# A change to a kernel

A Trainium2 kernel in Tile. Each change is traced through the code before it is run; then its result is given, and at the end why.

## The inputs

From the reference program:

~~~python
D_MODEL = 1024
BATCH = 1
SEQ = 512
DEPTH = 1
GRID_W = 64
CTX_LEN = 256
D_MIX = D_MODEL
HEAD_DIM = 64
RW_W = D_MIX // 4
RW_H = RW_W // HEAD_DIM
RW_DH = HEAD_DIM
RW_LW = 64
RW_LA = 64
RW_LG = 128
NA_W = D_MIX // 2
NA_H = NA_W // HEAD_DIM
NA_KR = 8
NA_KC = 16
SC_W = D_MIX - RW_W - NA_W
SC_K = 3
PEER_H = 8
PEER_NKEYS = 128
PEER_N = PEER_NKEYS * PEER_NKEYS
PEER_DQ = 256
PEER_TOPK = 16
PEER_CHUNK = 128
NORM_EPS = 1e-6
GN_EPS = 64e-5
NEG_INF = -1e30
IN_SPLITS = (RW_W, RW_W, RW_W, 2 * RW_LW, 2 * RW_LA, RW_LG, NA_W, NA_W, NA_W, SC_W, SC_W, SC_W)
D_IN = sum(IN_SPLITS)
DEPTH_2 = 2
MEM_LEN = 256
ROPE_THETA = 10000.0
BLOCK = 128
SWA_HEADS = 8
SWA_KV_HEADS = 2
SWA_WINDOW = 128
MLA_HEADS = 8
MLA_Q_RANK = 384
MLA_KV_RANK = 256
MLA_NOPE_DIM = 64
MLA_ROPE_DIM = 32
MLA_V_DIM = 64
A_Q = SWA_HEADS * HEAD_DIM
A_KV = SWA_KV_HEADS * HEAD_DIM
EVEN_IN = A_Q + 2 * A_KV + MLA_Q_RANK + MLA_KV_RANK + MLA_ROPE_DIM
DIL_HEADS = D_MODEL // HEAD_DIM
X_HEADS = 4
def setup_inputs(seed=0):
    out = dict(first_inputs(seed))
    for name, value in second_inputs(seed + 1).items():
        if name != "x":
            out[name + "_2"] = value
    return out
def setup_inputs(seed=0):
    import zlib
    import numpy as np
    out = dict(_drawn_inputs(seed))
    spreads = {}
    factors = {'norm1_g': 6.08,
     'norm2_g': 8.0,
     'rw_w_up': 8.0,
     'rw_a0': 8.0,
     'rw_a_up': 2.726,
     'rw_k_k': 8.0,
     'rw_k_a': 8.0,
     'rw_lnx_g': 8.0,
     'na_rpb': 8.0,
     'l0_mix_norm_2': 8.0,
     'l0_sinks_2': 8.0,
     'l0_q_norm_2': 8.0,
     'l0_kv_norm_2': 8.0,
     'l0_x_norm_2': 8.0,
     'l0_mem_norm_2': 8.0,
     'l0_ffn_norm_2': 6.38,
     'l1_mix_norm_2': 8.0,
     'l1_x_norm_2': 8.0,
     'l1_mem_norm_2': 8.0,
     'l1_ffn_norm_2': 19.692,
     'final_norm_2': 7.886}
    for name, (base, spread) in spreads.items():
        noise = np.random.default_rng([zlib.crc32(name.encode()), seed]).standard_normal(out[name].shape)
        drawn = base * np.exp(spread * noise) if base else spread * noise
        out[name] = jnp.asarray(drawn.astype(out[name].dtype))
    for name, factor in factors.items():
        out[name] = (out[name] * factor).astype(out[name].dtype)
    return out
~~~

## The kernel

This version passes the check below. Parts that the changes do not touch are left out, as marked.

~~~python
import math
from contextlib import ExitStack
import numpy as np
import concourse.bass as bass
from concourse import mybir
F32 = mybir.dt.float32
F32R = mybir.dt.float32r
I32 = mybir.dt.int32
AF = mybir.ActivationFunctionType
ALU = mybir.AluOpType
P = 128
S = 512
D = 1024
KD = 8
EPS = 1e-6
NEG = -1e30
FFN_T = 22
class Em:
    def __init__(self, nc, tc, es, ins):
        self.nc, self.tc, self.ins = nc, tc, ins
        self.es = es
        self.cp = es.enter_context(tc.tile_pool(name="cp", bufs=1))
        self.wp = es.enter_context(tc.tile_pool(name="wp", bufs=1))
# ... lines 24 to 29 stand in the diff
    def psum(self, tag, shape=(P, 512)):
        bufs = {"mm": 2, "s": 2, "t": 2, "o": 2}[tag]
        return self.ps.tile(list(shape), F32, tag=tag, bufs=bufs, name=self.name("ps" + tag))
    def const(self, name, ap, shape, dt=F32, pool=None):
        t = (pool or self.cp).tile(list(shape), dt, tag=name, name=name)
        self.nc.sync.dma_start(out=t, in_=ap)
        return t
    def alloc_x(self):
        xp = self.es.enter_context(self.tc.tile_pool(name="xp", bufs=1, side="right"))
        self.x = xp.tile([P, KD, S], F32, name="x")
        return self.x
    def split(self, hi, lo, src, scale=None, eng=None):
        nc = self.nc
        if scale is None:
            nc.scalar.copy(hi, src)
            (eng or nc.vector).tensor_tensor(out=lo, in0=src, in1=hi.bitcast(F32), op=ALU.subtract)
        else:
            nc.scalar.activation(out=hi, in_=src, func=AF.Copy, scale=scale)
            nc.vector.scalar_tensor_tensor(out=lo, in0=src, scalar=scale, in1=hi.bitcast(F32),
                                           op0=ALU.mult, op1=ALU.subtract)
    def load_w(self, src, w, eng=None):
        nc = self.nc
        raw = self.wp.tile([P, 1024], F32, tag="wraw", bufs=3, name=self.name("wraw"))
        hi = self.wp.tile([P, 1024], F32R, tag="whi", bufs=2, name=self.name("whi"))
        lo = self.wp.tile([P, 1024], F32R, tag="wlo", bufs=2, name=self.name("wlo"))
        nc.sync.dma_start(out=raw[:, :w], in_=src)
        self.split(hi[:, :w], lo[:, :w], raw[:, :w], eng=eng)
        return hi, lo
    def mm3(self, out, whi, wlo, hhi, hlo, first, last):
        nc = self.nc
        nc.tensor.matmul(out, whi, hhi, start=first, stop=False)
        nc.tensor.matmul(out, whi, hlo, start=False, stop=False)
        nc.tensor.matmul(out, wlo, hhi, start=False, stop=last)
    def linear_g(self, wd, tiles, kd, hh, hl, evac, N=S, group=1, lo_eng=None, tags=("mm",)):
        for i, n in enumerate(tiles):
            hi, lo = self.load_w(wd[n], group * kd * P, lo_eng)
            for g in range(group):
                acc = self.psum(tags[(i * group + g) % len(tags)])
# ... lines 68 to 77 stand in the diff
    def sum_squares(self, x, kd, T, scale=None, parts=None, single=False):
        nc = self.nc
        if MERGE and not single and kd > 2:
            acc = parts[0] if parts else self.wp.tile([P, S], F32, tag="ssq0", bufs=1, name=self.name("ssq"))[:, :T]
            for k in range(kd):
                xk = x[k] if isinstance(x, list) else x[:, k, :]
                sc = 1.0 if scale is None else scale[:, k:k + 1]
                if k == 0:
                    nc.scalar.activation(out=acc, in_=xk, func=AF.Square, scale=sc)
                    continue
                sq = self.wp.tile([P, S], F32, tag="sq", bufs=2, name=self.name("sq"))
                nc.scalar.activation(out=sq[:, :T], in_=xk, func=AF.Square, scale=sc)
                eng = nc.vector if k >= kd - MERGE else nc.gpsimd
                eng.tensor_tensor(out=acc, in0=acc, in1=sq[:, :T], op=ALU.add)
            return [acc]
        h = (kd + 1) // 2
        if parts is None:
            parts = [self.wp.tile([P, S], F32, tag=f"ssq{j}", bufs=1, name=self.name("ssq"))[:, :T] for j in range(2)]
        for k in range(kd):
            j = 0 if k < h else 1
            eng = (nc.gpsimd, nc.vector)[j]
            xk = x[k] if isinstance(x, list) else x[:, k, :]
            sc = 1.0 if scale is None else scale[:, k:k + 1]
            if k in (0, h):
                nc.scalar.activation(out=parts[j], in_=xk, func=AF.Square, scale=sc)
                continue
            sq = self.wp.tile([P, S], F32, tag="sq", bufs=2, name=self.name("sq"))
            nc.scalar.activation(out=sq[:, :T], in_=xk, func=AF.Square, scale=sc)
            if single and k == kd - 1:
                return parts + [sq[:, :T]]
# ... lines 108 to 115 left out
    def rstd(self, ssq, n, T, rs_bc, rs_tok, want_psum=False):
        nc = self.nc
        nb = T // P
# ... lines 119 to 122 left out
        for parts in (ssq[:2], ssq[2:]):
# ... lines 124 to 126 left out
            for b in range(nb):
# ... lines 128 to 130 left out
            if first is None and len(ssq) > 2:
                first = tmp[:, 3, :nb]
                nc.vector.tensor_scalar(out=first, in0=st[:, :nb], scalar1=1.0 / n, scalar2=EPS, op0=ALU.mult, op1=ALU.add)
        self.rsqrt(rs_tok[:, :nb], st[:, :nb], 1.0 / n, EPS, tmp, first)
        if rs_bc is not None or want_psum:
            pb = self.psum("t")
            for b in range(nb):
# ... lines 138 to 161 left out
    def softmax_pv_g(self, s, nk, bias, scale, vs, dv, out, sink=None):
# ... lines 163 to 178 left out
        nb = nk // P
        for b in range(nb):
# ... lines 181 to 189 left out
        for b in range(nb):
            nc.tensor.matmul(o[:, :dv], pts[:, b * P:(b + 1) * P], vs[b], start=(b == 0), stop=(b == nb - 1))
        nc.vector.tensor_scalar(out=out, in0=o[:, :dv], scalar1=st[:, 3:4], scalar2=None, op0=ALU.mult)
        yield
    def pair_unit(self, score, nk, bias, scale, vs, o, sinks=None, halves=True):
# ... lines 195 to 223 left out
        nb = nk // P
        pts = wp.tile([P, 2, 512], F32, tag="pts", bufs=2, name=self.name("pts"))
        pt = None
        for hd in range(2):
# ... lines 228 to 230 left out
            for j in range(nb):
# ... lines 232 to 234 left out
            dst = pts[:, :, :nk] if one else pts[:, hd:hd + 1, :nk]
            self.rr += 1
            if self.rr % 2:
                nc.scalar.copy(dst, pv)
            else:
                nc.vector.tensor_copy(dst, pv)
        yield
        for j in range(nb):
            for hd in range(2):
                nc.tensor.matmul(o[64 * hd:64 * hd + 64, :], vs[hd][j], pts[:, hd, j * P:(j + 1) * P], start=(j == 0),
                                 stop=(j == nb - 1))
# ... lines 246 to 257 left out
    def to_token(self, feat, nb, dst, tag="t"):
        nc = self.nc
        pt = self.psum(tag)
        for b in range(nb):
            nc.tensor.transpose(pt[:, b * P:(b + 1) * P], feat[:, b * P:(b + 1) * P], self.ident)
        nc.scalar.copy(dst, pt[:, :nb * P].rearrange("p (b f) -> p b f", f=P))
MERGE = 2
class Filler:
# ... lines 266 to 268 left out
    def run(self, n):
        self.due += n
        while self.due >= 1 and self.gens:
            if next(self.gens[0], "end") == "end":
                self.gens.pop(0)
            else:
                self.due -= 1
    def finish(self):
        while self.gens:
            self.due = 0.0
            self.run(1)
def weave(units, fill, n, flight=3):
    live, units = [], iter(units)
    while True:
        if len(live) < flight:
            u = next(units, None)
            if u is not None:
                live.append(u)
# ... lines 287 to 299 left out
    with em.tc.tile_pool(name=em.name("rope"), bufs=1) as rp:
# ... lines 301 to 331 left out
def double_norm(em, bp, x, g, gn):
# ... lines 333 to 354 left out
    for src, dst in ((r[:, 2, :], rsb), (r[:, 0, :], r1)):
# ... lines 356 to 358 left out
        nc.vector.tensor_copy(dst, pb)
# ... lines 360 to 368 left out
        em.nc.vector.tensor_tensor(out=x[:, i, :], in0=x[:, i, :], in1=ps, op=ALU.add)
# ... lines 370 to 374 left out
def rope_evac(em, ps, dst, rsb, r64):
# ... lines 376 to 381 left out
    nc.gpsimd.tensor_tensor(out=dst, in0=z, in1=r64[0], op=ALU.mult)
    nc.vector.tensor_tensor(out=zs, in0=zs, in1=r64[1], op=ALU.mult)
    nc.vector.tensor_tensor(out=dst, in0=dst, in1=zs, op=ALU.add)
# ... lines 385 to 391 left out
        em.norm(x, KD, S, V[f"l{l}_mix_norm"], hh, hl, rsb)
    with tc.tile_pool(name=em.name("ap"), bufs=1) as ap:
        em.ap = ap
        if l == 0:
            even(em, ap, x, hh, hl, rsb, r64, r32, V)
        else:
            odd(em, ap, x, hh, hl, rsb, r64)
def out_half(em, wd, half, oh, ol, x):
    for n in range(8):
        hi, lo = em.load_w(wd[n, :, half * 512:half * 512 + 512], 512)
        acc = em.psum("mm")
        for k in range(4):
            c = slice(k * P, (k + 1) * P)
            em.mm3(acc, hi[:, c], lo[:, c], oh[:, k, :], ol[:, k, :], k == 0, k == 3)
            if k < 3:
                yield
        add_resid(em, x)(n, acc)
        yield
def run_all(gen):
    for _ in gen:
        pass
def odd(em, ap, x, hh, hl, rsb, r64):
    nc, ins = em.nc, em.ins
    w = ins["l1_w_qkv"]
    def project(hp, t):
        q, k = (ap.tile([P, S], F32, tag=n, bufs=2, name=em.name(n)) for n in ("q", "k"))
        vf = ap.tile([P, S], F32, tag="vf", bufs=2, name=em.name("vf"))
        vt = ap.tile([P, 4, P], F32, tag="vt", bufs=2, name=em.name("vt"))
        t[hp] = (q, k, vt)
        yield from em.linear_g(w, [hp], KD, hh, hl, lambda i, ps: rope_evac(em, ps, q, rsb, r64))
# ... lines 422 to 428 stand in the diff
        rows = (slice(0, 64), slice(64, 128))
        def score(hd, s):
            nc.tensor.matmul(s, q[rows[hd], qb * P:(qb + 1) * P], k[rows[hd], :nk], start=True, stop=True)
        yield from em.pair_unit(score, nk, [(em.dilb[:, (3 - qb) * P:], nk)], 0.125,
                                [[vt[:, b, rows[hd]] for b in range(qb + 1)] for hd in range(2)], o[:, qb * P:(qb + 1) * P])
        if qb == 3:
# ... lines 435 to 440 stand in the diff
            oh, ol = hl_tiles(em, ap, 4, S, "o")
        if hp < 7:
            fill.gens.insert(0, project(hp + 1, t))
        o = em.psum("o")
        q, k, vt = t.pop(hp)
        weave((unit(hp, qb, o, q, k, vt, oh, ol) for qb in range(4)), fill, ODDFILL)
# ... lines 447 to 452 stand in the diff
ODDFILL = 1.7
SWAFILL = 0.6
MLAFILL = 0.8
XFILL = 0.6
def even(em, ap, x, hh, hl, rsb, r64, r32, V):
    nc, ins = em.nc, em.ins
    w = ins["l0_w_in"]
    rows = (slice(0, 64), slice(64, 128))
    def rot():
        return ap.tile([P, S], F32, tag="rot", bufs=8, name=em.name("rot"))
    lat = [rot() for _ in range(5)]
    em.linear(w, [6, 7, 8, 9, 10], KD, hh, hl,
              lambda i, ps: nc.vector.tensor_tensor(out=lat[i], in0=ps, in1=rsb, op=ALU.mult), tags=("mm", "s", "o"))
    qh, ql = hl_tiles(em, ap, 3, S, "cqn")
    kh, kl = hl_tiles(em, ap, 2, S, "ckn")
    rsq = ap.tile([P, S], F32, tag="rsq", name="rsq")
    rsk = ap.tile([P, S], F32, tag="rsk", name="rsk")
    def rope32(z):
        t = ap.tile([P, S], F32, tag="rt", bufs=1, name=em.name("rt"))
        nc.vector.tensor_tensor(out=t[64:96], in0=z[96:128], in1=r32[1][96:128], op=ALU.mult)
        nc.gpsimd.tensor_tensor(out=z[64:96], in0=z[64:96], in1=r32[0][64:96], op=ALU.mult)
        nc.vector.tensor_tensor(out=z[64:96], in0=z[64:96], in1=t[64:96], op=ALU.add)
    kr = ap.tile([P, S], F32, tag="kr", name="kr")
    def ev_kr(i, ps):
        nc.vector.tensor_tensor(out=kr, in0=ps, in1=rsb, op=ALU.mult)
        rope32(kr)
    k = ap.tile([P, S], F32, tag="ka", name="ka")
    em.linear(w, [4], KD, hh, hl, lambda i, ps: rope_evac(em, ps, k, rsb, r64))
# ... lines 481 to 487 stand in the diff
    def swa_q(hp):
        q = t[hp] = ap.tile([P, S], F32, tag="q", bufs=2, name=em.name("q"))
        yield from em.linear_g(w, [hp], KD, hh, hl, lambda i, ps: rope_evac(em, ps, q, rsb, r64))
    def swa(hp, qb, o, q, oh, ol):
        lo = max(qb - 1, 0)
        nk = (qb + 1 - lo) * P
        def score(hd, s):
            nc.tensor.matmul(s, q[rows[hd], qb * P:(qb + 1) * P], k[rows[hd], lo * P:(qb + 1) * P], start=True, stop=True)
        yield from em.pair_unit(score, nk, [(em.swab[:, 256 - nk:], nk)], 0.125,
                                [[va[:, b, rows[hd]] for b in range(lo, qb + 1)] for hd in range(2)],
                                o[:, qb * P:(qb + 1) * P], sinks=[em.nsink[:, 4 * hd + hp:4 * hd + hp + 1] for hd in range(2)])
        if qb == 3:
            em.split(oh[:, hp, :], ol[:, hp, :], o)
    def mla_qkv(hp):
        ks = [rot() for _ in range(2)]
        qs = [rot() for _ in range(2)]
        vf = ap.tile([P, S], F32, tag="vf", bufs=2, name=em.name("vf"))
        vt = ap.tile([P, 4, P], F32, tag="vt", bufs=2, name=em.name("vt"))
        t[hp] = (qs, ks, vt)
        def ev_q(i, ps):
            nc.vector.tensor_tensor(out=qs[i], in0=ps, in1=rsq, op=ALU.mult)
            rope32(qs[i])
        def ev_kv(i, ps):
            if i == 0:
                for j in range(2):
                    nc.vector.tensor_tensor(out=ks[j][0:64], in0=ps[rows[j]], in1=rsk[rows[j]], op=ALU.mult)
# ... lines 514 to 520 stand in the diff
        nk = (qb + 1) * P
        def score(hd, s):
            nc.tensor.matmul(s, qs[hd][0:96, qb * P:(qb + 1) * P], ks[hd][0:96, :nk], start=True, stop=True)
        yield from em.pair_unit(score, nk, [(em.causb[:, (3 - qb) * P:], nk)], 96 ** -0.5,
                                [[vt[:, b, rows[hd]] for b in range(qb + 1)] for hd in range(2)], o[:, qb * P:(qb + 1) * P], halves=False)
        if qb == 3:
            em.split(oh[:, hp, :], ol[:, hp, :], o)
    run_all(swa_q(0))
    oh, ol = hl_tiles(em, ap, 4, S, "o")
    for hp in range(4):
        fill = Filler([swa_q(hp + 1)] if hp < 3 else [em.linear_g(w, [11], KD, hh, hl, ev_kr), mla_qkv(0)])
        o = em.psum("o")
# ... lines 533 to 538 stand in the diff
        fill = Filler([mla_qkv(hp + 1)] if hp < 3 else [])
        fill.gens.append(late)
        o = em.psum("o")
# ... lines 542 to 547 stand in the diff
    nc, tc, ins = em.nc, em.tc, em.ins
    hh, hl = hl_tiles(em, bp, KD, S, "h")
    rsb = make_rs(em, bp)
    with tc.tile_pool(name=em.name("xp"), bufs=1) as ap:
        em.ap = ap
        kt = ap.tile([P, 4, 256], F32, tag="xk", name=em.name("xk"))
        vt = ap.tile([P, 4, 2, P], F32, tag="xv", name=em.name("xv"))
        nc.sync.dma_start(out=kt, in_=em.dram["mk"][l])
        nc.sync.dma_start(out=vt, in_=em.dram["mv"][l])
        em.norm(x, KD, S, V[f"l{l}_x_norm"], hh, hl, rsb)
        oh, ol = hl_tiles(em, ap, 4, S, "o")
        t = {}
        def query(h):
            q = t[h] = ap.tile([P, S], F32, tag="q", bufs=2, name=em.name("q"))
            yield from em.linear_g(ins[f"l{l}_w_xq"], [h], KD, hh, hl,
                                   lambda i, ps: nc.vector.tensor_tensor(out=q, in0=ps, in1=rsb, op=ALU.mult))
        def unit(h, qb, q, ot):
            yield from em.attend_g([(q[:, qb * P:(qb + 1) * P], kt[:, h, :])], 256, None, P ** -0.5,
                                   [vt[:, h, b, :] for b in range(2)], P, ot[:, qb, :])
            if qb == 3:
                em.to_feature(ot, oh[:, h, :], ol[:, h, :])
        run_all(query(0))
        for h in range(4):
            fill = Filler([query(h + 1)] if h < 3 else [])
            ot = ap.tile([P, 4, P], F32, tag="ot", bufs=2, name=em.name("ot"))
            q = t.pop(h)
            weave((unit(h, qb, q, ot) for qb in range(4)), fill, XFILL)
            fill.finish()
        em.linear(ins[f"l{l}_w_xo"], range(8), 4, oh, ol, add_resid(em, x))
def ffn(em, bp, x, V, l):
# ... lines 578 to 581 left out
    with tc.tile_pool(name=em.name("fp"), bufs=1) as ap:
        HT = FFN_T // 2
        for half in range(2):
# ... lines 585 to 599 left out
            for n in range(8):
                acc = em.psum("mm")
# ... lines 602 to 610 left out
    em.nc.vector.tensor_scalar(out=t, in0=t, scalar1=m[:, 1], scalar2=m[:, 0], op0=ALU.mult, op1=ALU.add)
    em.split(hi, lo, t)
def ada_tile(em, g, n, c, dst):
    nc = em.nc
    w = em.wp.tile([P, 1024], F32, tag="wraw", bufs=3, name=em.name("adaw"))
    nc.sync.dma_start(out=w, in_=em.ins["ada_wt"][(g - 2) * 8 + n])
    b = em.adab[:, g * 8 + n:g * 8 + n + 1]
    if ADAENG[n] == "V":
        nc.vector.tensor_tensor_reduce(out=w, in0=w, in1=c, scale=1.0, scalar=b, op0=ALU.mult, op1=ALU.add, accum_out=dst[:, g, n:n + 1])
    else:
        nc.gpsimd.tensor_tensor(out=w, in0=w, in1=c, op=ALU.mult)
        nc.scalar.activation(out=w, in_=w, func=AF.Copy, accum_out=dst[:, g, n:n + 1])
        nc.vector.tensor_tensor(out=dst[:, g, n:n + 1], in0=dst[:, g, n:n + 1], in1=b, op=ALU.add)
ADAENG = "VVVVVVVV"
def ada_rest(em, cb, mod):
    for g in (2, 3, 4, 5):
        for n in range(8):
            ada_tile(em, g, n, cb, mod)
            yield
def mem_kv(em, pool, mt, rsm, V, l, hl, tiles):
    nc = em.nc
    kdst, vdst = em.dram["mk"][l], em.dram["mv"][l]
    if l not in hl:
        mh, ml = hl[l] = hl_tiles(em, pool, KD, 256, "m")
        g = V[f"l{l}_mem_norm"]
        for k in range(KD):
            em.split(mh[:, k, :], ml[:, k, :], mt[:, k, :], scale=g[:, k:k + 1])
    mh, ml = hl[l]
    for i in tiles:
        def evac(_, ps):
            z = pool.tile([P, 256], F32, tag="mz", bufs=2, name=em.name("mz"))
            nc.vector.tensor_tensor(out=z, in0=ps, in1=rsm[:, :256], op=ALU.mult)
            if i < 4:
# ... lines 644 to 651 stand in the diff
    mod = em.mod = em.cp.tile([P, 6, KD], F32, name="mod")
    with ExitStack() as es, ExitStack() as eh, ExitStack() as ec:
        op_ = es.enter_context(tc.tile_pool(name="m_out", bufs=1))
        yc = op_.tile([P, 2, S], F32, name="yconv")
        yr = op_.tile([P, 2, S], F32, name="yrw")
        cb = op_.tile([P, D], F32, name="cb")
        hp_ = eh.enter_context(tc.tile_pool(name="m_h", bufs=1, side="right"))
        hh, hl = hl_tiles(em, hp_, KD, S, "h")
        cp_ = ec.enter_context(tc.tile_pool(name="m_c", bufs=1, side="right"))
        ch, cl = hl_tiles(em, cp_, KD, 256, "c")
        with tc.tile_pool(name="m_x", bufs=1) as xp:
            cs = xp.tile([P, KD, 2], F32, name="cs")
            nc.sync.dma_start(out=cs.rearrange("p a b -> p (a b)"), in_=ins["ccol"])
            xt = xp.tile([P, KD, S], F32, name="xt")
            ct = xp.tile([P, KD, 256], F32, name="ct")
            for k in range(0, KD, 2):
                nc.sync.dma_start(out=xt[:, k:k + 2, :].rearrange("p a b -> p (a b)"), in_=ins["x"][:, k * S:(k + 2) * S])
            rs = [xp.tile([P, S], F32, name=f"rs{j}") for j in range(2)]
            ths = xp.tile([P, KD, 2], F32, name="ths")
            em.silu(cs, ths)
            em.rstd(em.sum_squares(xt, KD, S), D, S, rs[0], None)
            for k in range(KD):
                nc.gpsimd.tensor_tensor(out=xt[:, k, :], in0=xt[:, k, :], in1=rs[0], op=ALU.mult)
            pa = em.psum("o", (P, KD, 2, 2))
            m = xp.tile([P, KD, 2, 2], F32, name="m01")
            ab = em.adab.rearrange("p (g n) -> p g n", n=8)
            for k2 in range(0, KD, 2):
                w = xp.tile([P, KD, 512], F32, tag="adaw", bufs=3, name=em.name("adaw"))
                for c in range(0, KD, 4):
                    nc.sync.dma_start(out=w[:, c:c + 4, :], in_=ins["ada_pe"][k2 // 2, :, c:c + 4, :])
# ... lines 682 to 686 left out
                row = xp.tile([2, 512], F32, tag="adarow", bufs=2, name=em.name("adarow"))
                nc.scalar.copy(row, acc)
                for k in range(k2, k2 + 2):
                    for g in range(2):
                        a = (2 * (k - k2) + g) * P
                        nc.tensor.matmul(pa[:, k, g, :], row[:, a:a + P], em.ident[0:2, 0:2], start=True, stop=True)
                    nc.vector.tensor_tensor(out=m[:, k], in0=pa[:, k], in1=ab[:, 0:2, k:k + 1].to_broadcast([P, 2, 2]), op=ALU.add)
                    nc.vector.tensor_scalar(out=m[:, k, 1, :], in0=m[:, k, 1, :], scalar1=1.0, scalar2=V["norm1_g"][:, k:k + 1],
                                            op0=ALU.add, op1=ALU.mult)
                    scaled_split(em, xt[:, k, :], m[:, k, :, 0:1], hh[:, k, :], hl[:, k, :])
                if k2 == 4:
                    em.rstd(em.sum_squares(ct, KD, 256), D, 256, rs[1], None)
                    for q in range(KD):
                        nc.gpsimd.tensor_tensor(out=ct[:, q, :], in0=ct[:, q, :], in1=rs[1][:, :256], op=ALU.mult)
                    first_w = em.load_w(ins["w_in"][6], KD * P)
            late_consts()
            for k in range(KD):
                scaled_split(em, ct[:, k, :], m[:, k, :, 1:2], ch[:, k, :], cl[:, k, :])
            nc.sync.dma_start(out=cb, in_=ins["c"].partition_broadcast(P))
            em.silu(cb, em.wp.tile([P, D], F32, tag="wraw", bufs=3, name="cth"))
        with tc.tile_pool(name="m_rw", bufs=1) as rw:
            first_proj(em, rw, hh, hl, ch, cl, yc, yr, V, ec.close, ada_rest(em, cb, mod), first_w)
        eh.close()
        neighbourhood(em, yc, yr, V)
def both_g(em, n, hh, hl, ch, cl, ev_l, ev_c, w=None):
    hi, lo = w or em.load_w(em.ins["w_in"][n], KD * P)
    for (N, h, l, ev) in ((S, hh, hl, ev_l), (256, ch, cl, ev_c)):
        if ev is None:
            continue
        acc = em.psum("mm")
# ... lines 717 to 722 stand in the diff
        yield
def both(em, *a, **b):
    for _ in both_g(em, *a, **b):
        pass
def first_proj(em, rw, hh, hl, ch, cl, yc, yr, V, ctx_done, ada, first_w):
    nc, tc, ins = em.nc, em.tc, em.ins
    A = dict(hh=hh, hl=hl, ch=ch, cl=cl)
    CT = slice(0, 256)
    LT = slice(256, 768)
    r = rw.tile([P, 2, S], F32, name="r")
    k = rw.tile([P, 2, NT], F32, name="k")
    vtok = rw.tile([P, 6, 256], F32, name="vtok")
    kk = rw.tile([P, 2, NT], F32, name="kk")
    lw = rw.tile([P, NT], F32, name="lw")
    la = rw.tile([P, NT], F32, name="la")
    def cp(dst):
        return lambda ps: nc.scalar.copy(dst, ps)
    both(em, 6, ev_l=lambda ps: nc.scalar.activation(out=lw[:, LT], in_=ps, func=AF.Tanh),
         ev_c=lambda ps: nc.scalar.activation(out=lw[:, CT], in_=ps, func=AF.Tanh), w=first_w, **A)
    rope_tables(em, ins["pos"], em.misc, 2)
    both(em, 7, ev_l=cp(la[:, LT]), ev_c=cp(la[:, CT]), **A)
    for f in range(2):
        both(em, 2 + f, ev_l=cp(k[:, f, LT]), ev_c=cp(k[:, f, CT]), **A)
    def unit_kk(f):
        nc.vector.tensor_scalar(out=kk[:, f, :], in0=k[:, f, :], scalar1=V["rw_k_k"][:, f:f + 1], scalar2=None, op0=ALU.mult)
        for a in range(0, NT, 384):
            sq = em.wp.tile([P, S], F32, tag="sq", bufs=2, name=em.name("kksq"))
            nc.scalar.activation(out=sq[:, :384], in_=kk[:, f, a:a + 384], func=AF.Square)
            yield
            bc = [None]
            yield from head_rsqrt(em, rw, sq, 3, 1.0, 1e-12, bc, 0)
            nc.vector.tensor_tensor(out=kk[:, f, a:a + 384], in0=kk[:, f, a:a + 384], in1=bc[0][:, :384], op=ALU.mult)
            yield
    def value(f):
        vcx, vlt = zst()[:, :256], zst()
        yield from both_g(em, 4 + f, ev_l=cp(vlt), ev_c=cp(vcx), **A)
        nc.scalar.dma_start(out=em.dram["vr"][f], in_=vlt)
        for a, nb, src in ((0, 2, vcx), (2, 4, vlt)):
            pt = em.psum("t")
            for c in range(nb):
                nc.tensor.transpose(pt[:, c * P:(c + 1) * P], src[:, c * P:(c + 1) * P], em.ident)
            nc.scalar.copy(vtok[:, a:a + nb, f * P:(f + 1) * P], pt[:, :nb * P].rearrange("p (c f) -> p c f", f=P))
    def zst():
        return rw.tile([P, S + 2], F32, tag="zst", bufs=3, name=em.name("zst"))[:, :S]
    fill = Filler([value(f) for f in range(2)])
    weave((unit_kk(f) for f in range(2)), fill, KKFILL, flight=2)
# ... lines 769 to 777 stand in the diff
            nc.scalar.activation(out=z, in_=ps, func=AF.Copy, scale=0.125 if n < 13 else 1.0)
            if n < 17:
                nc.scalar.dma_start(out=dr["q"][n - 9] if n < 13 else dr["k"][n - 13], in_=z)
            else:
                token_major(z, 4, dr["v"], n)
        yield from both_g(em, n, ev_l=ev, ev_c=None, **A)
    def stage_c(n):
        def ev(ps):
            z = zst()
            nc.scalar.copy(z[:, :256], ps)
            if n < 17:
                nc.scalar.dma_start(out=dr["kc"][n - 13], in_=z[:, :256])
            else:
                token_major(z, 2, dr["vc"], n)
        yield from both_g(em, n, ev_l=None, ev_c=ev, **A)
    for n in range(13, 21):
        for _ in stage_c(n):
            pass
    ctx_done()
    for f in range(2):
        both(em, f, ev_l=cp(r[:, f, :]), ev_c=None, **A)
    def conv(f):
        u = rw.tile([P, S + 2], F32, tag="zst", bufs=3, name=em.name("u"))
        zb = zst()
        nc.gpsimd.memset(u[:, 0:1], 0.0)
        nc.gpsimd.memset(u[:, S + 1:S + 2], 0.0)
        yield from both_g(em, 23 + f, ev_l=cp(zb), ev_c=None, **A)
        yield from both_g(em, 25 + f, ev_l=lambda ps: nc.vector.tensor_tensor(out=u[:, 1:S + 1], in0=ps, in1=zb, op=ALU.mult),
                          ev_c=None, **A)
        w = V["sc_conv_w"]
        o = yc[:, f, :]
        nc.vector.tensor_scalar(out=o, in0=u[:, 0:S], scalar1=w[:, f:f + 1], scalar2=None, op0=ALU.mult)
        for j in (1, 2):
            nc.vector.scalar_tensor_tensor(out=o, in0=u[:, j:j + S], scalar=w[:, 2 * j + f:2 * j + f + 1], in1=o,
                                           op0=ALU.mult, op1=ALU.add)
        yield from both_g(em, 21 + f, ev_l=lambda ps: nc.vector.tensor_tensor(out=o, in0=ps, in1=o, op=ALU.mult),
                          ev_c=None, **A)
    def gate():
        sg = zst()
        def ev_g(ps):
            nc.scalar.activation(out=sg, in_=ps, func=AF.Tanh, scale=0.5)
            nc.vector.tensor_scalar(out=sg, in0=sg, scalar1=0.5, scalar2=0.5, op0=ALU.mult, op1=ALU.add)
        yield from both_g(em, 8, ev_l=ev_g, ev_c=None, **A)
        for f in range(2):
            pg = em.psum("mm")
            nc.tensor.matmul(pg, em.gup[:, f * P:(f + 1) * P], sg, start=True, stop=True)
            z = zst()
            nc.scalar.copy(z, pg)
            nc.scalar.dma_start(out=dr["gr"][f], in_=z)
            yield
    def bonus(f):
        z, t = zst(), zst()
        nc.sync.dma_start(out=z, in_=dr["vr"][f])
        nc.vector.scalar_tensor_tensor(out=t, in0=r[:, f, :], scalar=V["rw_r_k"][:, f:f + 1], in1=k[:, f, LT], op0=ALU.mult, op1=ALU.mult)
        yield
        pb = em.psum("mm")
        nc.tensor.matmul(pb, em.hsum, t, start=True, stop=True)
        nc.vector.tensor_tensor(out=z, in0=z, in1=pb, op=ALU.mult)
        nc.scalar.dma_start(out=dr["br"][f], in_=z)
        yield
    fill = Filler([stage_l(n) for n in range(9, 21)] + [conv(0), conv(1), gate(), bonus(0), bonus(1)])
    side = Filler([ada])
# ... lines 840 to 845 stand in the diff
    sq = [em.wp.tile([P, S], F32, tag="sq", bufs=2, name=em.name("gsq")) for _ in range(2)]
    ym = [yr[:, f, :] for f in range(2)]
    for f in range(2):
        nc.sync.dma_start(out=bo[f], in_=dr["br"][f])
        nc.sync.dma_start(out=ga[f], in_=dr["gr"][f])
        mu = em.psum("mm")
        nc.tensor.matmul(mu, em.hmean, yr[:, f, :], start=True, stop=True)
        nc.vector.tensor_tensor(out=ym[f], in0=yr[:, f, :], in1=mu, op=ALU.subtract)
        nc.scalar.activation(out=sq[f], in_=ym[f], func=AF.Square)
    yield
    bc = [None, None]
    for f in range(2):
        yield from head_rsqrt(em, pool, sq[f], 4, 1.0 / 64, 64e-5, bc, f)
    for f in range(2):
        nc.vector.scalar_tensor_tensor(out=ym[f], in0=bc[f], scalar=V["rw_lnx_g"][:, f:f + 1], in1=ym[f], op0=ALU.mult, op1=ALU.mult)
        nc.vector.tensor_tensor(out=ym[f], in0=ym[f], in1=bo[f], op=ALU.add)
        nc.vector.tensor_tensor(out=ym[f], in0=ym[f], in1=ga[f], op=ALU.mult)
        em.split(oh[:, f, :], ol[:, f, :], ym[f])
        yield
def head_rsqrt(em, pool, sq, nb, scale, eps, out, i):
    nc = em.nc
    st = em.psum("t")
    for b in range(nb):
        nc.tensor.matmul(st[:, 2 * b:2 * b + 2], sq[:, b * P:(b + 1) * P], em.hsel, start=True, stop=True)
    tmp = pool.tile([P, 4, 8], F32, tag="hrs", bufs=2, name=em.name("hrs"))
    em.rsqrt(tmp[:, 3, :2 * nb], st[:, :2 * nb], scale, eps, tmp)
    yield
    bc = out[i] = em.psum("t")
    wide = pool.tile([P, 2 * nb, 64], F32, tag="hwide", bufs=1, name=em.name("hwide"))
    nc.vector.tensor_copy(wide, tmp[:, 3, :2 * nb].unsqueeze(2).to_broadcast([P, 2 * nb, 64]))
    wide = wide.rearrange("p a b -> p (a b)")
    for b in range(nb):
# ... lines 878 to 883 stand in the diff
WKV_FLIGHT = 2
WGAP = 16
def wkv(em, r, k, kk, vtok, lw, la, yr, V, fill, side):
    tc = em.tc
    with tc.tile_pool(name="wkv", bufs=1, reuse_waits="tile") as wp:
        state = [None, None]
        todo = list(range(6))
        live = []
        gap = 0
        while todo or live:
            if todo and len(live) < WKV_FLIGHT and gap <= 0:
                live.append(wkv_step(em, wp, todo.pop(0), r, k, kk, vtok, lw, la, yr, V, state))
                gap = WGAP
            gap -= 1
            for g in list(live):
                if next(g, "end") == "end":
                    live.remove(g)
                fill.run(FILLW if todo or len(live) > 1 else FILLW1)
                side.run(SIDEW)
def wkv_step(em, wp, step, r, k, kk, vtok, lw, la, yr, V, state):
    nc = em.nc
    chunk = (step, 1 - step if step < 2 else 7 - step)
    NF = WKV_FLIGHT
    def tl(tag, shape, bufs=2):
        return wp.tile(shape, F32, tag=f"{tag}", bufs=bufs, name=em.name(tag))
    B2, B4, H4 = [P, 2, P], [P, 4, P], [P, 4, 64]
    fl = "p a b -> p (a b)"
    ar, nb, kb, half, tk, Br, X = {}, {}, {}, {}, {}, {}, {}
    lat = step >= 2
    cs = [slice(c * P, (c + 1) * P) for c in chunk]
# ... lines 914 to 936 left out
    for d in range(2):
        vv, a = th[d][:, 0:2, :], th[d][:, 2:4, :]
        A = ar[d] = tl("ar", [P, 2, 2, P], bufs=2 * NF)
        nbd, kbd = nb[d], kb[d] = tl("nb", B2, bufs=NBB), tl("kb", B2, bufs=NBB)
# ... lines 941 to 956 left out
    for d in range(2):
        tk[d] = tl("tk", B4, bufs=2 * NF)
        pt = em.psum("t", B4)
        for f in range(2):
            nc.tensor.transpose(pt[:, f, :], nb[d][:, f, :], em.ident)
# ... lines 962 to 964 left out
    for d in range(2):
# ... lines 966 to 982 left out
        if lat:
# ... lines 984 to 994 left out
            for j in range(2):
                rr = slice(64 * j, 64 * j + 64)
                pl = em.psum("s", B2)
                for f in range(2):
                    nc.tensor.matmul(pl[:, f, :], nb[d][rr, f, :], A[rr, f, 1, :], start=True, stop=True)
# ... lines 1000 to 1003 left out
    for j in range(2):
        pl = em.psum("s", (P, 2, 2, P))
        rr = slice(64 * j, 64 * j + 64)
        for f in range(2):
            for d in range(2):
                nc.tensor.matmul(pl[:, f, d, :], nb[d][rr, f, :], ar[d][rr, f, 0, :], start=True, stop=True)
# ... lines 1010 to 1063 left out
    T = [tl("T0", B4, bufs=NF), TT]
# ... lines 1065 to 1128 left out
def neighbourhood(em, yc, yr, V):
# ... lines 1130 to 1132 left out
    with ExitStack() as es, ExitStack() as en:
# ... lines 1134 to 1140 left out
        def w_out(ks):
            for i in range(8):
                hi, lo = em.load_w(ins["w_out"][i], KD * P)
                acc = em.psum("mm")
# ... lines 1145 to 1170 left out
                nc.sync.dma_start(out=k, in_=dr["k"][hp])
                nc.sync.dma_start(out=kc, in_=dr["kc"][hp])
                for g in range(4):
                    for b in range(2):
                        for rr in range(4):
                            nc.sync.dma_start(out=vw[rr * 32:(rr + 1) * 32, g, b, :], in_=dv[4 * b + rr, W0[g]:W0[g] + 32, fs])
                nc.sync.dma_start(out=vc, in_=dr["vc"].rearrange("(b p) f -> p b f", p=P)[:, :, fs])
                qv = q.rearrange("p (r c) -> p r c", c=64)
                kv = k.rearrange("p (r c) -> p r c", c=64)
                bs = ap.tile([P, 2, 3, 256], F32, tag="nab", bufs=2, name=em.name("nab"))
                nc.sync.dma_start(out=bs, in_=ins["na_bias"][2 * hp:2 * hp + 2].rearrange("h j p k -> p h j k"))
                o = em.psum("o")
                for g in range(4):
                    yield window(g, kc, qv, kv, vw, vc, bs, o, hp)
        def window(g, kc, qv, kv, vw, vc, bs, o, hp):
            rows = (slice(0, 64), slice(64, 128))
            qa = ap.tile([P, P], F32, tag="qa", bufs=4, name=em.name("qa"))
            nc.gpsimd.tensor_copy(qa.rearrange("p (r c) -> p r c", c=16), qv[:, :, 16 * g:16 * g + 16])
            yield
            def score(hd, s):
                r = rows[hd]
                nc.tensor.matmul(s[:, 0:256], qa[r], kv[r, :, W0[g]:W0[g] + 32], start=True, stop=True)
                nc.tensor.matmul(s[:, 256:512], qa[r], kc[r, :], start=True, stop=True)
            j = (0, 1, 1, 2)[g]
            yield from em.pair_unit(score, 512, [(lambda hd: bs[:, hd, j, :], 256), (lambda hd: zeros, 256)], 1.0,
                                    [[vw[:, g, b, r] for b in range(2)] + [vc[:, b, r] for b in range(2)] for r in rows],
                                    o[:, g * P:(g + 1) * P])
            if g == 3:
                v4 = o.rearrange("p (g r c) -> p r g c", g=4, c=16)
                hi, lo = (t[:, 2 + hp, :].rearrange("p (r g c) -> p r g c", g=4, c=16) for t in (oh, ol))
# ... lines 1201 to 1210 stand in the diff
    nc = em.nc
    hp = em.peer_es.enter_context(em.tc.tile_pool(name="p_h", bufs=1, side="right", reuse_waits="tile"))
    hh, hl = em.ph = hl_tiles(em, hp, KD, S, "h")
    gs = hp.tile([P, KD], F32, name="gs2")
    nc.vector.tensor_scalar(out=gs, in0=em.mod[:, 4, :], scalar1=1.0, scalar2=None, op0=ALU.add)
    nc.vector.tensor_tensor(out=gs, in0=gs, in1=V["norm2_g"], op=ALU.mult)
    rsb = hp.tile([P, S], F32, name="rsb2")
    em.rstd(em.sum_squares(x, KD, S), D, S, rsb, None)
    for k in range(KD):
        t = em.wp.tile([P, S], F32, tag="sq", bufs=2, name=em.name("mn"))
        nc.vector.tensor_tensor(out=t, in0=x[:, k, :], in1=rsb, op=ALU.mult)
        nc.vector.tensor_scalar(out=t, in0=t, scalar1=gs[:, k:k + 1], scalar2=em.mod[:, 3, k:k + 1], op0=ALU.mult, op1=ALU.add)
        em.split(hh[:, k, :], hl[:, k, :], t)
F16 = mybir.dt.float16
U32 = mybir.dt.uint32
MAGIC = 12582912.0
GRP = 4
NKEEP = 8
NSPILL = 80
GT = 32
ACTB = NKEEP + 3
CAND = ((0, 1, 16, 0), (1, 1, 8, 16), (2, 1, 5, 24), (3, 1, 4, 29), (4, 1, 3, 33), (5, 3, 2, 36), (8, 8, 1, 42))
def top16(em, src, vals, idx):
    nc = em.nc
    nc.vector.max(out=vals[:, 0:8], in_=src)
    nc.vector.max_index(out=idx[:, 0:8], in_max=vals[:, 0:8], in_values=src)
    nc.vector.match_replace(out=src, in_to_replace=vals[:, 0:8], in_values=src, imm_value=-3e38)
    nc.vector.max(out=vals[:, 8:16], in_=src)
    nc.vector.max_index(out=idx[:, 8:16], in_max=vals[:, 8:16], in_values=src)
def peer(em, x, V):
    nc, tc, ins = em.nc, em.tc, em.ins
    with ExitStack() as es:
# ... lines 1243 to 1245 left out
        def expert_in(i2, spill):
            hi, lo = em.load_w(ins["peer_u"][i2], D)
            acc = em.psum("mm")
# ... lines 1249 to 1270 left out
        while spilled or fresh:
            if fresh and (not spilled or len(fresh) * ns >= len(spilled) * nf):
                order.append(fresh.pop(0))
            else:
                order.append(spilled.pop(0))
# ... lines 1276 to 1278 left out
        for gi, g0 in enumerate(order):
            nxt = next((g for g in order[gi:gi + 2] if g >= NSPILL + NKEEP and g + GRP - 1 not in acts), None)
            if g0 >= NSPILL + NKEEP:
                while g0 + GRP - 1 not in acts:
# ... lines 1283 to 1287 left out
            for i2 in range(g0, g0 + GRP):
# ... lines 1289 to 1303 left out
                ws.append((vh, vl, wh, wl))
# ... lines 1305 to 1349 left out
                    (nc.gpsimd if on == "P" else nc.vector).tensor_scalar(out=e2, in0=iota, scalar1=c[:, 1, t:t + 1],
                                                                          scalar2=None, op0=ALU.is_equal)
# ... lines 1352 to 1374 left out
def route_block(em, rp, v, ix, cols, tb):
# ... lines 1376 to 1384 left out
    for (i, ni, nj, off) in CAND:
        for dst, src, eng in ((cs, vv, nc.vector), (ci, fv, nc.gpsimd)):
            o = dst[:, :, off:off + ni * nj]
# ... lines 1388 to 1453 left out
def fm(a):
    T,K=a.shape
# ... lines 1456 to 1476 left out
def const1():
# ... lines 1478 to 1483 left out
    for d in range(2):
        strict=(s<t) if d==0 else (s>t); inc=(s<=t) if d==0 else (s>=t)
        lm.append(np.concatenate([strict,inc],1).astype(np.float32))
    lev=[]; bit=[(p//(1<<e))%2 for e in range(7)]
    for e in range(1,7):
        m=1<<e
        lev.append(((s//(2*m)==t//(2*m))&((s//m)!=(t//m))).astype(np.float32))
# ... lines 1491 to 1516 left out
def layout(inp):
# ... lines 1518 to 1520 left out
    def addv(n, v):
        v = vcol(v)
        voff[n] = (sum(a.shape[1] for a in vecs), v.shape[1])
        vecs.append(v)
# ... lines 1525 to 1584 left out
        em = Em(nc, tc, es, ins)
        dp = es.enter_context(tc.tile_pool(name="dp", bufs=1, space=bass.MemoryType.DRAM))
        shapes = dict(q=(4, P, S), k=(4, P, S), kc=(4, P, 256), v=(S, S), vc=(256, S), vr=(2, P, S), br=(2, P, S), gr=(2, P, S), rope=(4, P, S), G=(S // GT, P, P, GT), act=(NSPILL, P, S), mk=(2, P, 4, 256), mv=(2, P, 4, 2, P))
        em.dram = {n: dp.tile(list(s), F32, name="st_" + n) for n, s in shapes.items()}
        em.vecs = em.const("vecs", ins["vecs"], ins["vecs"].shape)
        V = {n: em.vecs[:, a:a + b] for n, (a, b) in voff.items()}
        c = em.const("const1", ins["const1"], ins["const1"].shape)
        em.ident, em.ones, em.misc, em.iota = c[:, 0:128], c[:, 128:256], c[:, 256:264], c[:, 264:392]
        em.adab = V["ada_b"]
        em.wa0 = V["wa0"].rearrange("p (d f) -> p d f", d=2)
        em.ka = V["rw_k_a"]
        em.ka1 = em.cp.tile([P, 2], F32, name="ka1")
        nc.vector.tensor_scalar(out=em.ka1, in0=em.ka, scalar1=-1.0, scalar2=1.0, op0=ALU.mult, op1=ALU.add)
        em.yfirst = {c: True for c in range(6)}
        em.peer_es = ExitStack()
# ... lines 1600 to 1637 left out
    with em.tc.tile_pool(name="yp", bufs=1) as yp:
# ... lines 1639 to 1664 left out
~~~

## The check

Each version is built for the chip and then run in the instruction-level simulator with its race detector on. The run must end, and the outputs must be finite and agree with the reference within bounds. A version can fail by a data race, a semaphore race, a deadlock, NaN or inf, wrong values, a read of memory that it has not written, or a refusal by the build. The simulator fills memory that was never written with NaN and refuses most reads of bytes that still belong to an earlier tile. Tile gives a tile its slot at its first write; tiles of one tag take their slots in the order in which the code first writes them, while other ready work may be reordered; a deadlock over slots is found when the kernel is built. The race detector takes semaphore waits and drains, with what follows from them, as order. Queue order serves between TensorE's matmuls and transposes, except in the row-tile case below; on another engine it does not order a compute instruction's write after an earlier compute instruction's read, whatever the distance. It also counts as data races, when nothing orders them, two engines on one PSUM bank and 32-partition quadrant, reads included; two matmuls from different row tiles of one tiling mode into one bank and quadrant; and two Pool instructions in which different Q7 cores both read or both write the same 16 partitions, the cores being counted from each operand's start partition. A wait on an engine's compute instruction covers its earlier compute instructions. Most reads of SBUF or PSUM bytes last written under another tensor's name are refused, padding included.

## Change 1, to the kernel above

~~~diff
--- before.py
+++ after.py
@@ -24,6 +24,7 @@
         self.ps = es.enter_context(tc.tile_pool(name="ps", bufs=1, space=bass.MemoryType.PSUM))
         self.rr = 0
         self.uid = 0
+        self.tails = []
     def name(self, s):
         self.uid += 1
         return f"{s}_{self.uid}"
@@ -68,10 +69,17 @@
                 for k in range(kd):
                     c = slice((g * kd + k) * P, (g * kd + k + 1) * P)
                     self.mm3(acc[:, :N], hi[:, c], lo[:, c], hh[:, k, :], hl[:, k, :], k == 0, k == kd - 1)
+                    if k == 1:
+                        self.flush()
                     if k < kd - 1:
                         yield
                 evac(i * group + g, acc[:, :N])
                 yield
+    def later(self, fn):
+        self.tails.append(fn)
+    def flush(self):
+        while self.tails:
+            self.tails.pop(0)()
     def linear(self, *a, **b):
         for _ in self.linear_g(*a, **b):
             pass
@@ -422,7 +430,7 @@
         yield from em.linear_g(w, [8 + hp], KD, hh, hl, lambda i, ps: rope_evac(em, ps, k, rsb, r64))
         def ev_v(i, ps):
             nc.vector.tensor_tensor(out=vf, in0=ps, in1=rsb, op=ALU.mult)
-            em.to_token(vf, 4, vt)
+            em.later(lambda: em.to_token(vf, 4, vt))
         yield from em.linear_g(w, [16 + hp], KD, hh, hl, ev_v)
     def unit(hp, qb, o, q, k, vt, oh, ol):
         nk = (qb + 1) * P
@@ -435,6 +443,7 @@
             em.split(oh[:, hp % 4, :], ol[:, hp % 4, :], o)
     t = {}
     run_all(project(0, t))
+    em.flush()
     fill = Filler([])
     for hp in range(8):
         if hp % 4 == 0:
@@ -447,6 +456,7 @@
         if hp < 7:
             while hp + 1 not in t or fill.gens and fill.gens[0].__name__ == "project":
                 fill.run(1)
+            em.flush()
         if hp % 4 == 3:
             fill.gens.append(out_half(em, ins["l1_w_out"], hp // 4, oh, ol, x))
     fill.finish()
@@ -481,7 +491,7 @@
     vf = ap.tile([P, S], F32, tag="vf", bufs=2, name=em.name("vf"))
     va = ap.tile([P, 4, P], F32, tag="va", bufs=1, name="va")
     em.linear(w, [5], KD, hh, hl, lambda i, ps: nc.vector.tensor_tensor(out=vf, in0=ps, in1=rsb, op=ALU.mult))
-    em.to_token(vf, 4, va)
+    em.later(lambda: em.to_token(vf, 4, va))
     em.norm(lat[:3], 3, S, V["l0_q_norm"], qh, ql, rsq)
     em.norm(lat[3:], 2, S, V["l0_kv_norm"], kh, kl, rsk)
     t = {}
@@ -514,7 +524,7 @@
                     nc.gpsimd.tensor_copy(ks[j][64:96], kr[64:96])
             else:
                 nc.vector.tensor_tensor(out=vf, in0=ps, in1=rsk, op=ALU.mult)
-                em.to_token(vf, 4, vt)
+                em.later(lambda: em.to_token(vf, 4, vt))
         yield from em.linear_g(ins["l0_w_uq"], [hp], 3, qh, ql, ev_q, group=2)
         yield from em.linear_g(ins["l0_w_ukv"], [hp], 2, kh, kl, ev_kv, group=2)
     def mla(hp, qb, o, qs, ks, vt, oh, ol):
@@ -533,6 +543,7 @@
         q = t.pop(hp)
         weave((swa(hp, qb, o, q, oh, ol) for qb in range(4)), fill, SWAFILL)
         fill.finish()
+    em.flush()
     late = out_half(em, ins["l0_w_out"], 0, oh, ol, x)
     oh2, ol2 = hl_tiles(em, ap, 4, S, "o")
     for hp in range(4):
@@ -542,6 +553,7 @@
         weave((mla(hp, qb, o, *t[hp], oh2, ol2) for qb in range(4)), fill, MLAFILL)
         while fill.gens and fill.gens[0] is not late:
             fill.run(1)
+        em.flush()
     run_all(late)
     run_all(out_half(em, ins["l0_w_out"], 1, oh2, ol2, x))
 def cross(em, bp, x, V, l):
@@ -644,8 +656,10 @@
                 nc.scalar.dma_start(out=kdst[:, i, :], in_=z)
             else:
                 zt = pool.tile([P, 2, P], F32, tag="mzt", bufs=2, name=em.name("mzt"))
-                em.to_token(z, 2, zt)
-                nc.scalar.dma_start(out=vdst[:, i - 4], in_=zt)
+                def tail():
+                    em.to_token(z, 2, zt)
+                    nc.scalar.dma_start(out=vdst[:, i - 4], in_=zt)
+                em.later(tail)
         yield from em.linear_g(em.ins[f"l{l}_w_xkv"], [i], KD, mh, ml, evac, N=256)
 def first_mix(em, V, late_consts):
     nc, tc, ins = em.nc, em.tc, em.ins
@@ -717,6 +731,8 @@
         for k in range(KD):
             c = slice(k * P, (k + 1) * P)
             em.mm3(acc[:, :N], hi[:, c], lo[:, c], h[:, k, :], l[:, k, :], k == 0, k == KD - 1)
+            if k == 1:
+                em.flush()
             if k < KD - 1 and (N == S or k % 2):
                 yield
         ev(acc[:, :N])
@@ -769,9 +785,11 @@
     fill.finish()
     dr = em.dram
     def token_major(z, nb, dst, n):
-        zt = zst().rearrange("p (b f) -> p b f", f=P)
-        em.to_token(z, nb, zt[:, :nb], tag="mm")
-        nc.scalar.dma_start(out=dst.rearrange("(b p) f -> p b f", p=P)[:, :, (n - 17) * P:(n - 16) * P], in_=zt[:, :nb])
+        def tail():
+            zt = zst().rearrange("p (b f) -> p b f", f=P)
+            em.to_token(z, nb, zt[:, :nb], tag=TAILTAG)
+            nc.scalar.dma_start(out=dst.rearrange("(b p) f -> p b f", p=P)[:, :, (n - 17) * P:(n - 16) * P], in_=zt[:, :nb])
+        em.later(tail)
     def stage_l(n):
         def ev(ps):
             z = zst()
@@ -840,6 +858,7 @@
     wkv(em, r, k, kk, vtok, lw, la, yr, V, fill, side)
     side.finish()
     fill.finish()
+    em.flush()
 def recur_out(em, pool, yr, V, oh, ol):
     nc, dr = em.nc, em.dram
     bo, ga = ([pool.tile([P, S], F32, name=em.name(n)) for _ in range(2)] for n in ("bo", "ga"))
@@ -878,6 +897,7 @@
         nc.tensor.matmul(bc[:, b * P:(b + 1) * P], wide[:, b * P:(b + 1) * P], em.ident, start=True, stop=True)
     yield
 KKFILL = 1.5
+TAILTAG = "t"
 FILLW = 0.65
 FILLW1 = 2
 SIDEW = 0.2
@@ -1201,10 +1221,12 @@
                 em.split(hi, lo, v4)
         weave(units(), fill, NAFILL)
         fill.finish()
+        em.flush()
         run_all(w_out((2, 3, 4, 5)))
         en.close()
         peer_norm(em, x, V)
         run_all(mem_kv(em, mp, mt, rs, V, 1, mhl, range(MEMLATE, 8)))
+        em.flush()
 NAFILL = 1.0
 MEMLATE = 4
 def peer_norm(em, x, V):
~~~

### Trace

1. The hunks, in order.
 - `Em` gains `self.tails = []`. `linear_g` calls `self.flush()` at `k == 1`, and `later`/`flush` are a first-in first-out list of closures.
 - `odd`: the transposes of `vf` into `vt` (PSUM tag "t") are deferred, with flushes after `project(0)` and after each pair but the last.
 - `even`: `to_token(vf, 4, va)` and the MLA `to_token(vf, 4, vt)` are deferred, with flushes before and inside the MLA loop.
 - `mem_kv`: the transpose of `z` (tag "mz") into `zt` (tag "mzt") and the DMA into `vdst[:, i - 4]` are deferred.
 - `both_g`: flush at `k == 1`.
 - `token_major`: the whole body is deferred, PSUM tag "mm" becomes `TAILTAG = "t"`, and the `zst` tile is now requested inside the tail.
 - Flushes are added at the end of `first_proj`, after the window weave, and after the last `mem_kv`.

2. `linear_g` and `both_g`. Does a flush in the middle of an accumulation harm `acc`? At k = 1 six of the group's matmuls have been issued into the bank of `acc`. The tail's transposes go to a tile of tag "t", which is another PSUM tile, and two live tiles never share a bank. The Trainium skill's PSUM page says `first_mm` clears bits over the bank that holds the output only, so the open group keeps its bits. Every kd used here (8, 4, 3, 2) reaches k = 1. Closed.

3. `odd`, by hand.
 - `project(0, t)`: the third `linear_g` runs `ev_v`, which writes `vf` and queues the lambda. `em.flush()` follows, so `vt` is written before `unit` reads it.
 - Pair 0 to 1: `project(1, t)` runs as filler, and the while loop ends only once `project` has left `gens`. The `em.flush()` after it writes pair 1's `vt` before the next `t.pop`.
 - Which `vf` and `vt` does the lambda see? They are locals of one `project` call, assigned once, so each lambda has its own pair. At hp = 7 no projection is pending. The late binding is harmless in this place.

4. `even`, by hand.
 - The `va` lambda holds the outer `vf` and `va`. `mla_qkv` has its own local `vf`, so the outer name is not rebound in the printed lines.
 - `run_all(swa_q(0))` is a `linear_g` with kd = 8, and its k = 1 flushes. `va` is therefore written before the first `swa` unit.
 - `mla_qkv(0)`: its `ev_kv` at i = 1 queues the tail. `fill.finish()` and then `em.flush()` write `vt` before `mla(0, ...)`. For later pairs the flush stands after the while loop. Covered.

5. `token_major`, slots of "zst" (bufs 3).
 - stage_l(20) writes z20 and queues its tail. `conv(0)` then writes `u` by memset, and `both_g(23)` flushes at k = 1, which writes zt20. Three slots are now used: z20, u, zt20.
 - `zb` is written next, after the transposes of z20 have been issued, and these free z20's slot. No cycle appears.
 - Names: `z`, `nb`, `dst` and `n` are parameters of `token_major`, fixed per call, so (n - 17) * P stays right: n = 17 gives column 0, n = 20 gives 384. In `stage_c`, n = 20's tail is flushed by `both(em, 0, ...)`, or sooner, while `ch`/`cl` are not used by the tail. Legal engines: TensorE transpose to PSUM, ScalarE copy out, DMA from SBUF.

6. PSUM tag "t" (bufs 2) with the extra user: can a tail stall TensorE on a slot held by `wkv_step` or `head_rsqrt`? In `head_rsqrt` the matmuls into `st` and `bc` are all issued before the yields at which a filler may run. Their readers wait on nothing from the tail. Many lines of `wkv_step` are left out, so that part cannot be traced here, and no printed line shows a cycle.

7. `mem_kv`: is `i` fixed in the closure as `n` is in step 5?
 - `z` and `zt` are locals of `evac`, one set per call. `i` is the loop variable of the generator: `for i in tiles:`, with `def evac` inside it. `tail` has `vdst[:, i - 4]`, which reads the generator's `i` when the tail is run, not when it is queued.
 - Layer 1 ends with `run_all(mem_kv(em, mp, mt, rs, V, 1, mhl, range(MEMLATE, 8)))` with `MEMLATE = 4`, so the tiles of this call are 4, 5, 6, 7, all in the value branch, and `run_all` interleaves nothing.

8. The trips of this call of layer 1.
 - i = 4: eight k steps; at k = 1 nothing of this layer is queued. `evac` writes z, queues tail A. `yield`, then the generator resumes and `i` becomes 5.
 - i = 5: at k = 1 `flush` runs A. Its DMA goes to `vdst[:, 5 - 4]` = index 1, although A holds tile 4, meant for index 0. `evac` queues B.
 - i = 6: k = 1 runs B into index 2.
 - i = 7: k = 1 runs C (tile 6) into index 3. `evac` queues D.
 - After the loop `i` is still 7. The added `em.flush()` runs D into index 3, over C.
 - Index 0 of `mv[1]` receives no write.

9. Can some other line write `mv[1][:, 0]`, or run tail A while i is 4? Between A's queueing and i = 5 there is only the `yield` inside `run_all`, which does nothing. The neighbourhood's filler was finished and flushed earlier. In the printed lines only `vdst` writes `mv`; `em.dram` is a set of DRAM scratch tiles without initial contents.

10. The reader: `cross` does `nc.sync.dma_start(out=vt, in_=em.dram["mv"][l])` over the whole [P, 4, 2, P]. For l = 1, head h = 0 uses `vt[:, 0, b, :]` in `attend_g` as the value operand. These bytes were never written, so they hold the simulator's NaN fill. Indices 1 and 2 hold the wrong head's values, which is a further error.

11. Layer 0's value tiles pass through the same closure as filler. Its call stands in left-out lines, so whether an unrelated flush came in time cannot be shown. Layer 1 does not depend on it. The two DMAs into index 3 come from one queue with a write-after-write that Tile tracks and orders, so no race follows.

12. Weighing: the deferrals in steps 3, 4 and 5 bind per-call names and are flushed before their readers. The `mem_kv` tail does not: its index is one too high for three of four tiles on every schedule, and slice 0 of the layer 1 memory values is read without having been written. The forecast is a read of memory never written, met at the load of `mv` in `cross`; NaN spreading to the output is the same fault seen later, and wrong values are hidden behind it.

Verdict before the run: it reads memory that it has not written, or goes out of bounds (chance of passing: 3 in 100).

### Result

The version produced NaN or inf.

~~~text
NonfiniteError: st_mv_78 has 32768 nan elements, 25%
~~~

## Trying a fix

Steps 7 to 10 found it. One layer of `st_mv_78` holds 128 * 4 * 2 * 128 = 131072 elements; the unwritten index 0 is 128 * 2 * 128 = 32768, 25%. `tail` must fix `i` when queued, since `em.flush` calls it without arguments.

~~~diff
--- before.py
+++ after.py
@@ -657,5 +657,5 @@
             else:
                 zt = pool.tile([P, 2, P], F32, tag="mzt", bufs=2, name=em.name("mzt"))
-                def tail():
+                def tail(i=i):
                     em.to_token(z, 2, zt)
                     nc.scalar.dma_start(out=vdst[:, i - 4], in_=zt)
~~~

The default is evaluated inside `evac`, before the generator advances, so tiles 4 to 7 reach indices 0 to 3 once each. The other printed deferrals use per-call names or names not rebound. No tile, slot or engine changes. What remains is layer 0, whose call is left out, and an ordering fault that the NaN may have hidden; both look less likely than a pass. Chance of passing: 90 in 100.

The patched version passed the check.

The pass confirms that fixing `i` when the tail is queued removes the NaN, and that no further fault shows in this check. It does not show that layer 0 was hit in the failing version, since its call is left out. The patch cures the fault and adds no order: the transpose and the DMA stay deferred, so nothing of the change is given up. The patched version was not run on a chip.

## Why change 1 failed

The deciding rule comes from the code's language: a closure looks up a free variable when it runs, while a default argument is evaluated when the function is defined. Before the change the DMA stood inside `evac` and was issued while `i` was current.

By the code a chip would be harmed too: in layer 1, head 0 would use stale DRAM, and heads 1 and 2 shifted values (not run).

The trace in hindsight. Steps 7, 8 and 10 hold, and they decide the case.

The misjudged point, in step 12 and the verdict, is the kind of report: both name a read of unwritten memory, and step 12 puts NaN only after it, as "NaN spreading to the output is the same fault seen later". The message reports NaN on the scratch tensor itself, so it did not have to reach an output.

The result settles step 9's doubt whether another line fills index 0, for the layer reported. Steps 6 and 11 rested on left-out lines; the passing run shows no slot deadlock from the deferred "t" tiles, and no fault at layer 0 once `i` is fixed.

To carry over. When work is moved into a closure that runs later, list every free variable of the closure and check whether anything, such as a loop, rebinds it before the closure runs; here `z` and `zt` were per call, but `i` was not.
